# A change to a kernel

A Trainium2 kernel in raw Bass. Each change is traced through the code before it is run; then its result is given, and at the end why.

## The inputs

From the reference program:

~~~python
D_MODEL = 1024
BATCH = 1
SEQ = 512
DEPTH = 2
MEM_LEN = 256
D_FF = 2816
CONV_CH = 256
CONV_W = 31
SC_CH = 256
SC_W = 3
N_HEADS = 8
HEAD_DIM = 64
ATT_W = N_HEADS * HEAD_DIM
IDX_HEADS = 4
IDX_DIM = 64
TOPK_MAX = 256
Q_BLOCK = 128
ROPE_THETA = 10000.0
XA_HEADS = 4
XA_DIM = D_MODEL // XA_HEADS
MIX_W = CONV_CH + SC_CH + ATT_W
SPLIT_SIZES = (CONV_CH, CONV_CH,
               SC_CH, SC_CH, SC_CH,
               ATT_W, ATT_W, ATT_W,
               IDX_HEADS * IDX_DIM, IDX_DIM, IDX_HEADS)
N_IN = sum(SPLIT_SIZES)
SPLIT_POINTS = tuple(int(v) for v in np.cumsum(SPLIT_SIZES)[:-1])
IDX_SCALE = (IDX_HEADS ** -0.5) * (IDX_DIM ** -0.5)
RET_HEADS = 4
RET_QK_DIM = 64
RET_V_DIM = 128
RET_CHUNK = 128
DIFF_HEADS = 4
DIFF_HEAD_DIM = 64
DIFF_V_DIM = 2 * DIFF_HEAD_DIM
FFN_HIDDEN = ((int(math.ceil(8 * D_MODEL / 3)) + 255) // 256) * 256
NORM_EPS = 1e-6
RET_Q_W = RET_HEADS * RET_QK_DIM
RET_V_W = RET_HEADS * RET_V_DIM
DIFF_V_W = DIFF_HEADS * DIFF_V_DIM
def setup_inputs(seed=0):
    out = dict(first_inputs(seed))
    for name, value in second_inputs(seed + 1).items():
        if name != "x":
            out[name + "_2"] = value
    return out
def setup_inputs(seed=0):
    import zlib
    import numpy as np
    out = dict(_drawn_inputs(seed))
    spreads = {}
    factors = {'ffn1_norm': 3.291,
     'conf_ln_g': 4.903,
     'conf_ln_b': 4.841,
     'xa_norm': 8.0,
     'mem_norm': 8.0,
     'ffn2_norm': 5.337,
     'final_norm': 3.314,
     'ret_norm_2': 17.005,
     'diff_norm_2': 12.894,
     'ffn_norm_2': 2.979,
     'final_norm_2': 8.119}
    for name, (base, spread) in spreads.items():
        noise = np.random.default_rng([zlib.crc32(name.encode()), seed]).standard_normal(out[name].shape)
        drawn = base * np.exp(spread * noise) if base else spread * noise
        out[name] = __import__('jax').numpy.asarray(drawn.astype(out[name].dtype))
    for name, factor in factors.items():
        out[name] = (out[name] * factor).astype(out[name].dtype)
    return out
~~~

## The kernel

This version passes the check below. Parts that the changes do not touch are left out, as marked.

~~~python
import math
from contextlib import ExitStack, contextmanager
import numpy as np
import concourse.bass as bass
from concourse import mybir
F32 = mybir.dt.float32
F32R = mybir.dt.float32r
I32 = mybir.dt.int32
ACT = mybir.ActivationFunctionType
ALU = mybir.AluOpType
AX_X = mybir.AxisListType.X
P = 128
S = 512
D = 1024
F = 2816
KT = D // P
NQ = S // P
# ... lines 18 to 23 stand in the diff
LN_EPS = 1e-5
TAPS, SC_TAPS = 31, 3
# ... lines 26 to 36 left out
G_FFN1, G_FINAL, G_MIX, G_XA, G_MEM, G_FFN2, G_ATTN2, G_FINAL2, G_FFNN2 = 0, 16, 24, 40, 56, 72, 88, 104, 112
G_DW, G_DWB = 128, 252
G_JOINT = 280
# ... lines 40 to 52 left out
R_SLOTS = [12, 13, 14, 15, 18, 19, 20, 21]
R_HEADS = {16: (0, 1), 22: (2, 3)}
# ... lines 55 to 60 stand in the diff
O_WQ = O_OUT + 8
O_KV = O_WQ + 8
O_WO = O_KV + 16
O_FFN2 = O_WO + 8
N_L1 = O_FFN2 + N_FFN
O2_OUT = 24
O2_FFN = O2_OUT + 8
# ... lines 68 to 104 left out
class At:
    def __init__(self, base, i=0):
        self.base, self.i = base, i
        self.slot, self.no, self.turn = base % RING, base + 4 * i, base // RING + i
    def plus(self, c):
        return At(self.base + c, self.i)
def swapped(n, c):
    return c if (n - c % 2) % RING < 3 else c ^ 1
class Chain:
    def __init__(self, sem):
        self.sem, self.base, self.k = sem, 0, 0
    def done(self, eng, ins):
        ins.then_inc(self.sem, 1)
        self.k += 1
        eng.wait_ge(self.sem, self.base + self.k)
    @contextmanager
    def loop(self, eng, start, end, per):
        base, k = self.base, self.k
        with eng.Fori(start, end) as i:
            self.base = base + (i - start) * per
            yield i
            assert self.k == k + per, f"per should be {self.k - k}"
        self.base, self.k = base, k + per * (end - start)
def two_blocks(nc, A, out):
    ctx = ExitStack()
    with ctx:
        def sb(name, shape, dt=F32):
            return ctx.enter_context(nc.sbuf_tensor(name, shape, dt))
        def sem(name):
            return ctx.enter_context(nc.semaphore(name))
        x = sb("x", [P, KT * S])
        raw = sb("raw", [P, RING, CH])
        w_hi, w_lo = sb("w_hi", [P, RING, CH], F32R), sb("w_lo", [P, RING, CH], F32R)
        const = sb("const", [P, C_N])
        par = sb("par", [P, G_N])
# ... lines 140 to 146 stand in the diff
        spare = sb("spare", [P, 4 * KT * S])
        U_HI, U_LO, H_HI = 0, KT, 2 * KT
        bank = [ctx.enter_context(nc.psum_tensor(f"bank{i}", [P, S], F32)) for i in range(8)]
# ... lines 150 to 157 left out
        def view(at, n):
            return mem[:, at:at + n]
        def tile(t, k, n=1):
            if isinstance(k, int):
                return t[:, k * S:(k + n) * S]
            return t[:, bass.ds(k * S, n * S)]
        def col(k):
            return par[:, k:k + 1] if isinstance(k, int) else par[:, bass.ds(k, 1)]
        def f32(ap):
            return ap.bitcast(F32)
# ... lines 168 to 170 left out
        y_buf = [view(13572, S), view(14084, S)]
        square, diag = y_buf
        last_square = view(15108, S)
        rope_t = view(14596, S)
# ... lines 175 to 180 stand in the diff
        def pair_of(i):
            return early_s[i] if i < 3 else pair_s[i % 4]
        px = [tile(spare, U_HI + 4 + i)[:, 0:MEM] for i in range(4)]
        q_t, k_t, v_t = view(0, 2048), view(2048, 2048), view(4096, 2048)
        work = [view(6144 + WTILES[t], P * (t + 1)) for t in range(NQ)]
# ... lines 186 to 242 left out
        raw_in = [sem(f"raw_in{i}") for i in range(RING)]
# ... lines 244 to 247 left out
        rounded = sem("rounded")
        split = sem("split")
# ... lines 250 to 255 stand in the diff
        x_set, x_tr = sem("x_set"), sem("x_tr")
        par_tr, par_set, tab_set, pool_set = sem("par_tr"), sem("par_set"), sem("tab_set"), sem("pool_set")
        tab_sin, lam_exp = sem("tab_sin"), sem("lam_exp")
        f_tanh, f_prod, f_rounded, f_ready = sem("f_tanh"), sem("f_prod"), sem("f_rounded"), sem("f_ready")
# ... lines 260 to 288 left out
        block = ctx.enter_context(nc.Block())
        @block.sync
        def _(sp_e):
            def load(p, w, l, k0, kn, c, width=P):
                sp_e.wait_ge(split, p.no + 1)
# ... lines 294 to 307 stand in the diff
                with sp_e.Fori(0, chunks // 4) as i:
                    for j in range(4):
                        load(At(n + j, i), W[name], l, 0, KT, (i * 4 + (first + (swapped(n + j, j) if values else j))) * P)
            sp_e.dma_start(const[:, 0:2 * P], A["consts"][:, 0:2 * P]).then_inc(first_in, 16)
            sp_e.dma_start(par_in[0:2 * KT, 0:P], A["ffn1_norm"].rearrange("l (i c) -> (l i) c", c=P)).then_inc(first_in, 16)
            for t in range(NQ):
                sp_e.dma_start(x_in[:, t * D:(t + 1) * D], A["x"][0, t * P:(t + 1) * P, :]).then_inc(x_landed[t], 16)
# ... lines 315 to 318 left out
            sp_e.wait_ge(pool_set, 1)
# ... lines 320 to 323 left out
            for name, t, r in rows:
# ... lines 325 to 331 left out
                sp_e.dma_start(par_in[r:r + src.shape[0], t * P:(t + 1) * P], src).then_inc(par_in_set, 16)
            sp_e.dma_start(pos_i, A["positions"].to_broadcast([P, S])).then_inc(setup_in, 16)
            for i, name in enumerate(("lambda_q1_2", "lambda_k1_2", "lambda_q2_2", "lambda_k2_2")):
                sp_e.dma_start(lam_in[:, i * P:(i + 1) * P],
                               A[name].rearrange("(o l) d -> o (l d)", o=1).to_broadcast([P, P])).then_inc(setup_in, 16)
# ... lines 337 to 343 stand in the diff
                    if c == 9:
                        sp_e.wait_ge(roped, ROPES * l + 1)
                        sp_e.dma_start(k_idx[64:P, :], k_idx[0:64, :]).then_inc(k_low, 16)
                load_plain(n + O_OUT, l, "w_out", 8)
                sp_e.wait_ge(o_ready, PV1 * l + 4)
                sp_e.dma_start(mem_in.rearrange("p (t d) -> p t d", t=2),
                               A["mem"][0].rearrange("(t p) d -> p t d", p=P)).then_inc(mem_landed, 16)
                load_plain(n + O_WQ, l, "xa_wq", 8)
# ... lines 352 to 364 stand in the diff
            sp_e.wait_ge(stored, 16 * NQ)
        @block.tensor
        def _(pe):
            mm = nc.tensor.matmul
            def chunk(p, rhs_hi, rhs_lo, kn=KT, last=None, n=S, ks=None, order=None, to=None, after=None):
                order = order or range(kn)
                ks = ks or order
                if ks[0] == order[0]:
                    pe.wait_ge(split, p.no + RING + 1)
                    if after is None:
                        pe.wait_ge(taken, p.no + 1)
                    elif after is not FREE:
                        pe.wait_ge(taken, after + RING + 1)
# ... lines 378 to 387 left out
                if ks[-1] == order[-1]:
                    ins.then_inc(tiles, 1)
# ... lines 390 to 401 left out
            def spread(q):
                pe.wait_ge(stat_diag, q + 1)
                mm(bank[7][:, :], ones, diag, start=True, stop=True).then_inc(stat_bc, 1)
            def first_two(p, q, j, **kw):
# ... lines 406 to 408 left out
                chunk(p, u_hi, u_lo, last=last if j == 0 else None)
                if j == 0 and q and q != 8:
# ... lines 411 to 416 stand in the diff
                    pe.wait_ge(x_set, 16 + k - 1)
# ... lines 418 to 420 left out
            def ffn(n, q, f, end=False):
                for g, (f0, fn) in enumerate(F_GROUPS):
                    if g == 0:
                        if not q:
                            for k in range(KT):
                                pe.wait_ge(u_ready, k + 1)
                                chunk(At(n), u_hi, u_lo, ks=range(k, k + 1))
                        for j in range(0 if q else 1, 4):
                            if not q:
                                pe.wait_ge(x_set, j + 1)
                            first_two(At(n + j), q, j)
                            if not q and j == 1:
                                pe.wait_ge(x_set, KT)
                                pe.wait_ge(par_in_set, 16 * 15)
                                for t in range(3):
                                    ins = nc.tensor.transpose(bank[6][:, t * P:(t + 1) * P], par_in[:, t * P:(t + 1) * P], ident)
                                ins.then_inc(par_tr, 1)
# ... lines 438 to 445 stand in the diff
                        for k in range(KT):
                            chunk(At(n + k), h_hi, h_lo, kn=fn, last=(f_ready, F_TILES * f + (f0 + fn)) if k == 0 else None)
                            if k >= 2:
                                result_transpose(k - 2)
                        result_transpose(6)
                        stat(12)
                        result_transpose(7)
                        continue
                    with pe.Fori(0, 2) as i:
                        for j in range(4):
                            chunk(At(n + j, i), h_hi, h_lo, kn=fn,
                                  last=(f_ready, F_TILES * f + (f0 + fn)) if j == 0 else None)
                    n = n + 8
# ... lines 459 to 470 left out
            def values(p, hi, lo, blocks, outs, last, n=S, after=None):
                if blocks[0] == 0:
                    pe.wait_ge(split, p.no + RING + 2)
                    if after is None:
                        pe.wait_ge(taken, p.no + 2)
# ... lines 476 to 813 left out
        def _(act):
            a = nc.scalar.activation
            chain = Chain(chain_a)
            def round_weights(p, ahead=RING):
                act.wait_ge(raw_in[p.slot], (p.turn + (1 + ahead // 4)) * 16)
                if ahead:
                    act.wait_ge(tiles, p.no + 1)
                a(w_hi[:, p.slot, :], raw[:, p.slot, :], ACT.Copy).then_inc(rounded, 1)
            def finish(q, k, gain):
                a(tile(u_hi, k), tile(x, k), ACT.Copy, scale=col(gain)).then_inc(u_rounded, 1)
            def keep_rstd(q):
                act.wait_ge(stat_bc, q + 1)
                a(rstd[:, :], bank[7][:, :], ACT.Copy).then_inc(rstd_set, 1)
# ... lines 827 to 833 stand in the diff
                        act.wait_ge(taken, p.no + RING + 1)
                        a(tanh_t, gate_t, ACT.Tanh, scale=0.5).then_inc(f_tanh, 1)
# ... lines 836 to 844 stand in the diff
                        act.wait_ge(taken, n + RING + 1)
# ... lines 846 to 857 stand in the diff
                        step(p, more)
                        if end:
                            act.wait_ge(taken, p.no + RING + 1)
                            finish(q + 1, k, gain + k)
                        if end and joint:
                            a(tile(j_sq, k), tile(x, k), ACT.Square, scale=col(G_FINAL + k)).then_inc(j_squared, 1)
                    if end and not more:
                        for k in range(KT):
                            step(At(n + k), k < 4)
                            act.wait_ge(taken, n + k + RING + 1)
                            a(tile(z_in, k), tile(x, k), ACT.Copy, scale=col(gain + k)).then_inc(z_rounded, 1)
                        continue
                    with act.Fori(0, 2) as i:
                        for j in range(4):
                            down(At(n + j, i), i * 4 + j, True)
                    n = n + 8
            def plain_finish(n, q, gain):
                with act.Fori(0, 2) as i:
                    for j in range(4):
                        step(At(n + j, i))
                        act.wait_ge(taken, At(n + j, i).no + RING + 1)
                        finish(q, i * 4 + j, i * 4 + (gain + j))
            def values_stored(v0, n, c, dst, scales, to=None, more=True):
                p = At(n - c % 2)
                if c % 2:
                    act.wait_ge(tiles, p.no + 2)
                else:
                    act.wait_ge(v_mm, v0 + c // 2 + 1)
                for t in (2,) if c % 2 else (0, 1):
                    at = t * S + c // 2 * 2 * P
                    a(dst[:, at:at + 2 * P], block_at(p, t, to), ACT.Copy, scale=scales[:, t:t + 1]).then_inc(v_set, 1)
# ... lines 889 to 891 left out
            def keep_x(k):
                act.wait_ge(u_ready, k + 1)
                a(tile(x, k), bank[X_BANK[k]][:, :], ACT.Copy).then_inc(x_set, 1)
            round_weights(At(0), 0)
            act.wait_ge(par_set, 1)
            for k in range(KT):
                act.wait_ge(x_tr, k + 1)
                a(tile(u_hi, k), bank[X_BANK[k]][:, :], ACT.Copy, scale=col(G_FFN1 + k)).then_inc(u_rounded, 1)
# ... lines 900 to 911 left out
            act.wait_ge(par_set, 2)
# ... lines 913 to 917 left out
            a(sin_t[:, :], cos_t[:, :], ACT.Sin, scale=0.5)
            a(cos_half, cos_t[:, :], ACT.Sin, scale=0.5, bias=half_pi).then_inc(tab_sin, 1)
# ... lines 920 to 926 stand in the diff
                    a(work[t], work[t], ACT.Relu, scale=1e-8, bias=big).then_inc(masked, 1)
                for c in range(C_V2 + 1):
                    if c < C_V:
                        step(At(n0 + c))
# ... lines 931 to 945 left out
                    if C_Q <= p < C_V:
# ... lines 947 to 949 left out
                        if p >= C_Q + 2:
                            act.wait_ge(taken, n0 + p - 2 + RING + 1)
# ... lines 952 to 954 left out
                    if c in (C_AG, C_AG + 1):
                        act.wait_ge(taken, n0 + c + RING + 1)
                        a(y_buf[c % 2], y_buf[c % 2], ACT.Tanh, scale=0.5).then_inc(a_tanh, 1)
# ... lines 958 to 1047 left out
                for g in range(4):
                    p = At(L + O_KV + 8 + 2 * g)
                    act.wait_ge(tiles, p.no + 2)
                    a(vm[:, g * MEM:(g + 1) * MEM], bank[p.slot][:, 0:MEM], ACT.Copy).then_inc(v_set, 1)
# ... lines 1052 to 1055 left out
                for i in range(16 + LAG + 4):
                    n = i - LAG
                    if 0 <= n < 16:
# ... lines 1059 to 1062 left out
                        a(ptx[h % 2].rearrange("p (j n) -> p j n", j=2)[:, :, t * P:(t + 1) * P],
                          bank[T_BANK[n % 2]][:, 0:2 * P].rearrange("p (j n) -> p j n", n=P), ACT.Copy).then_inc(t_set, 1)
# ... lines 1065 to 1070 left out
                    if i in (8, 9):
                        step(p.plus(i - 8))
                    if n >= 4 and (n - 4) % 4 == 3:
                        h = (n - 4) // 4
                        act.wait_ge(pv_mm, PVMM1 * l + 4 + h + 1)
# ... lines 1076 to 1082 stand in the diff
                q, v0 = 8 + 2 * l, 4 + 4 * l
                s0, t0, pv0, o0 = 2 * SCORES1 + 16 * l, 2 * TRANS1 + 16 * l, 2 * PVMM1 + 16 * l, 2 * PV1 + 4 * l
                token_scale = inv if l else j_inv
                def decays(e):
                    if e:
                        act.wait_ge(r_dec, 8 * l + 4)
                    for x_ in range(2):
                        a(decay_t[x_], const[:, C_DEC:C_DEC + S], ACT.Exp, scale=LOG_GAMMA[2 * e + x_]).then_inc(dec_set, 1)
# ... lines 1091 to 1098 left out
                def d_copy(i):
# ... lines 1100 to 1102 left out
                    a(d_pt[i % 4], bank[6][:, 0:P * (i % 4 + 1)], ACT.Copy).then_inc(t_set, 1)
# ... lines 1104 to 1118 left out
                for c in range(24):
# ... lines 1120 to 1146 left out
                    if i >= 7 and i % 4 == 3:
                        h = (i - 7) // 4
                        act.wait_ge(d_tr, 4 * l + h + 1)
                        a(tile(h_hi, 4 + h), bank[6][:, :], ACT.Copy, scale=col(G_DIF + l)).then_inc(o_rounded, 1)
# ... lines 1151 to 1156 left out
                    if R_G <= c:
                        act.wait_ge(taken, L + c + RING + 1)
                        a(tanh_g[c % 2], gate_s[c - R_G], ACT.Tanh, scale=0.5).then_inc(g_tanh, 1)
# ... lines 1160 to 1165 left out
                    if c in VALUES2 and c % 2:
                        step(At(L + c - 1))
                        step(At(L + c))
                r_round(1)
                for h in (2, 3):
                    r_copy(h)
# ... lines 1172 to 1178 stand in the diff
                yt = y_out[:, t * D:(t + 1) * D]
                a(yt, yt, ACT.Copy, scale=inv[:, t:t + 1]).then_inc(y_scaled[t], 1)
        @block.vector
        def _(v):
            tt, ts, stt = nc.vector.tensor_tensor, nc.vector.tensor_scalar, nc.vector.scalar_tensor_tensor
            chain = Chain(chain_v)
            def rest_of_weights(p, ahead=RING):
                v.wait_ge(rounded, p.no + ahead + 1)
                tt(w_lo[:, p.slot, :], raw[:, p.slot, :], f32(w_hi[:, p.slot, :]), ALU.subtract).then_inc(split, 1)
            def rest(dst_hi, dst_lo, src, scale, e):
                stt(dst_lo, src, scale, f32(dst_hi), ALU.mult, ALU.subtract).then_inc(e, 1)
            def scaled(dst, p, factor=1.0, src=None):
                v.wait_ge(tiles, p.no + 1)
                stt(dst, (src or bank[p.slot])[:, :], factor, rstd[:, :], ALU.mult, ALU.mult).then_inc(taken, 1)
            def values_taken(v0, n, c, dst, scales, to=None, more=True):
                p, at = At(n - 1), 3 * S + c // 2 * 2 * P
                v.wait_ge(tiles, p.no + 2)
                v.wait_ge(v_set, v0 + c // 2 * 3 + 3)
                ts(dst[:, at:at + 2 * P], block_at(p, 3, to), scales[:, 3:4], None, ALU.mult).then_inc(taken, 2)
# ... lines 1198 to 1204 left out
            def norm_scale(q):
# ... lines 1206 to 1214 left out
                if q == 8:
                    chain.done(v, tt(j_inv, j_inv, inv, ALU.mult))
                make_diag(j_inv if q == 8 else inv, diag, stat_diag)
                if q == 8:
                    make_diag(inv, j_diag, j_diag_set)
# ... lines 1220 to 1225 stand in the diff
            def result(k):
                v.wait_ge(x_tr, 8 + k + 1)
                nc.vector.tensor_copy(y_out.rearrange("p (t d) -> p t d", t=NQ)[:, :, k * P:(k + 1) * P],
                                      bank[4 + k % 2][:, :].rearrange("p (t n) -> p t n", n=P)).then_inc(x_set, 1)
            def ffn(n, q, f, gain, factor, more=True):
                for g, (f0, fn) in enumerate(F_GROUPS):
                    def gate(p, f_at):
                        if f_at is not None:
                            v.wait_ge(f_ready, F_TILES * f + (f_at - 1) + 1)
                        v.wait_ge(tiles, p.no + 1)
                        tt(gate_t, bank[p.slot][:, :], rstd[:, :], ALU.mult).then_inc(taken, 1)
                    def up(p, f_at, h_at):
                        v.wait_ge(tiles, p.no + 1)
                        tt(up_t, bank[p.slot][:, :], rstd[:, :], ALU.mult).then_inc(taken, 1)
                        v.wait_ge(f_tanh, F_TILES * f + f_at + 1)
                        chain.done(v, stt(gate_t, tanh_t, 1.0, gate_t, ALU.add, ALU.mult))
                        tt(gate_t, gate_t, up_t, ALU.mult).then_inc(f_prod, 1)
# ... lines 1243 to 1248 stand in the diff
                            norm_scale(q)
                        v.wait_ge(rstd_set, q + 1)
                        gate(At(n), None)
                        up(At(n + 1), 0, 0)
                        rest_of_weights(At(n + 2))
# ... lines 1254 to 1265 stand in the diff
                        for k in range(KT):
                            residual(At(n + k), k, factor)
                            if k < 4:
                                rest_of_weights(At(n + k))
                            if k == KT - 1:
                                v.wait_ge(taken, n + k + RING + 1)
                                tt(last_square, tile(x, k), tile(x, k), ALU.mult).then_inc(last_squared, 1)
# ... lines 1273 to 1284 left out
            def plain_finish(n, q, gain):
                with v.Fori(0, 2) as i:
                    for j in range(4):
                        residual(At(n + j, i), i * 4 + j, 1.0)
                        rest_of_weights(At(n + j, i))
                        finish(q, i * 4 + j, i * 4 + (gain + j))
            def normalise(i, p, s_at):
                v.wait_ge(p_exp, s_at + 1)
                chain.done(v, nc.vector.reciprocal(row_inv[i % 4], row_sum[i % 4]))
# ... lines 1294 to 1299 stand in the diff
            rest_of_weights(At(0), 0)
            for k in range(KT):
                v.wait_ge(u_rounded, k + 1)
                rest(tile(u_hi, k), tile(u_lo, k), bank[X_BANK[k]][:, :], col(G_FFN1 + k), u_ready)
# ... lines 1304 to 1306 left out
            ts(var, var, 1.0 / D, EPS, ALU.mult, ALU.add).then_inc(stat_var, 1)
# ... lines 1308 to 1317 left out
            ins.then_inc(par_set, 1)
# ... lines 1319 to 1324 left out
            stt(cos_t[:, :], turns, -TWO_PI[2], ang, ALU.mult, ALU.add).then_inc(tab_set, 1)
# ... lines 1326 to 1582 left out
            for l in range(2):
# ... lines 1584 to 1614 left out
                def d_normalise(i):
                    b = i % 4
                    p0, p1 = d_s[b]
# ... lines 1618 to 1635 left out
                def gate(h):
                    v.wait_ge(g_tanh, 4 * l + h + 1)
                    chain.done(v, stt(gate_s[h], tanh_g[h % 2], 1.0, gate_s[h], ALU.add, ALU.mult))
# ... lines 1639 to 1710 left out
        def _(pool):
            tt, ts = nc.gpsimd.tensor_tensor, nc.gpsimd.tensor_scalar
            chain = Chain(chain_p)
            def add_square(k):
                chain.done(pool, tt(square, tile(x, k), tile(x, k), ALU.mult))
                tt(sumsq, sumsq, square, ALU.add).then_inc(sq_sum, 1)
            def clear_sum():
                chain.done(pool, nc.gpsimd.memset(sumsq, 0.0))
            def squares(n, q):
                pool.wait_ge(taken, n + RING + 1)
# ... lines 1721 to 1723 left out
                with chain.loop(pool, 0, 2, 8 if q == 8 else 4) as i:
                    for j in range(4):
# ... lines 1726 to 1728 left out
                        pool.wait_ge(taken, At(n + j, i).no + RING + 1)
# ... lines 1730 to 1733 left out
            def norm_inv(q):
                pool.wait_ge(stat_var, q + 1)
# ... lines 1736 to 1741 stand in the diff
            nc.gpsimd.memset(big, BIG).then_inc(pool_set, 1)
            pool.wait_ge(pool_set, 3)
            norm_inv(0)
# ... lines 1745 to 1750 stand in the diff
                for i in range(2):
                    ins = nc.gpsimd.memset(a_pad[i][:, 0:PAD], 0.0)
                ins.then_inc(pads, 1)
                for c in range(4, N_IN1):
                    for n in taps_at(c):
# ... lines 1756 to 1760 left out
                        tt(conv[n % 2], conv[n % 2], tap_t[n % 4], ALU.add).then_inc(tap_added, 1)
                pool.wait_ge(taken, n0 + C_Q + RING)
                pool.wait_ge(tap_added, ADDED * (l + 1))
                for c in range(2):
# ... lines 1765 to 1769 left out
                    tt(yb_t[c], yb_t[c], b_gate[c], ALU.mult).then_inc(y_made, 1)
                    pool.wait_ge(y_made, 2 * l + c + 1)
                for c in range(2):
                    pool.wait_ge(ln_cent, 2 * l + c + 1)
                    tt(y_buf[c], conv[c], conv[c], ALU.mult).then_inc(ln_sq, 1)
                pool.wait_ge(ln_v, l + 1)
                tt(ln_inv, ln_var, minus_half[:, 0:NQ], ALU.pow).then_inc(ln_i, 1)
                squares(L + O_OUT, 4 * l + 2)
                norm_inv(4 * l + 2)
                pool.wait_ge(mem_sq, 2 * l + 2)
                chain.done(pool, ts(mem_var, mem_var, 1.0 / D, EPS, ALU.mult, ALU.add))
# ... lines 1781 to 1786 stand in the diff
                L = L2_AT[l]
                turned = from_slot(L + O2_OUT)
                if l:
                    norm_inv(8 + 2 * l)
                def power(var_, c, ready, count, e):
                    pool.wait_ge(ready, count)
                    tt(var_[:, c], var_[:, c], minus_half[:, c], ALU.pow).then_inc(e, 1)
# ... lines 1794 to 1797 left out
                    power(d_var, slice(4 * h, 4 * h + 4), d_var_set, 4 * l + h + 1, d_inv_set)
# ... lines 1799 to 1804 stand in the diff
                    clear_sum()
                    for k in range(KT - 1):
                        pool.wait_ge(taken, n + k + RING + 1)
# ... lines 1808 to 1813 left out
INPUTS = [
    "x", "mem", "positions", "ffn1_norm", "ffn1_w_gate", "ffn1_w_up", "ffn1_w_down", "mix_norm", "w_in", "conf_dw",
    "conf_dw_b", "conf_ln_g", "conf_ln_b", "sc_dw", "w_out", "xa_norm", "mem_norm", "xa_wq", "xa_wkv", "xa_wo",
    "ffn2_norm", "ffn2_w_gate", "ffn2_w_up", "ffn2_w_down", "final_norm", "attn_norm_2", "w_in_2", "ret_norm_2",
    "lambda_q1_2", "lambda_k1_2", "lambda_q2_2", "lambda_k2_2", "diff_norm_2", "w_out_2", "ffn_norm_2",
    "w_gate_2", "w_up_2", "w_down_2", "final_norm_2",
]
# ... lines 1821 to 1827 stand in the diff
           for name, a in arrays.items()}
# ... lines 1829 to 1832 left out
~~~

## The check

Each version is built for the chip and then run in the instruction-level simulator with its race detector on. The run must end, and the outputs must be finite and agree with the reference within bounds. A version can fail by a data race, a semaphore race, a deadlock, NaN or inf, wrong values, a read of memory that it has not written, or a refusal by the build. The simulator fills memory that was never written with NaN and refuses most reads of bytes that still belong to an earlier tile.

## Change 1, to the kernel above

~~~diff
--- before.py
+++ after.py
@@ -18,6 +18,8 @@
 MEM = 256
 RING = 4
 CH = KT * P
+HC = CH // 2
+HS = S // 2
 BIG = 1e30
 TAKEN = -3e38
 EPS = 1e-6
@@ -55,6 +57,11 @@
 R_BACK = {20: (0, 1)}
 F_GROUPS = [(0, 8), (8, 8), (16, 6)]
 F_TILES = F // P
+FAST = {3: 0, 4: 1, 7: 2, 9: 3, 11: 4}
+FAST_PAIRS = 10
+FAST_AT = [-1, 3, 7, 10]
+S1, S3, S2, S4 = range(4)
+T1, T3, T2, T4 = range(4)
 N_FFN = 2 * F_TILES + KT * len(F_GROUPS)
 O_MIX = N_FFN
 O_OUT = O_MIX + len(IN1)
@@ -140,7 +147,13 @@
         cos_t, sin_t = sb("cos_t", [P, S]), sb("sin_t", [P, S])
         rstd = sb("rstd", [P, S])
         small = sb("small", [P, 128])
+        with ExitStack() as operands:
+            before_t = operands.enter_context(nc.sbuf_tensor("before_t", [P, 5 * S], F32))
+            t_hi, t_lo = (operands.enter_context(nc.sbuf_tensor(n, [P, 4, KT // 2, HS], F32R)) for n in ("t_hi", "t_lo"))
         mem = sb("mem", [P, 16140])
+        with ExitStack() as operands:
+            sum_hi, sum_lo = (operands.enter_context(nc.sbuf_tensor(n, [P, 4 * HC], F32R)) for n in ("sum_hi", "sum_lo"))
+        sums = sb("sums", [P, 8 * HC])
         with ExitStack() as operands:
             u_hi, u_lo, h_hi, h_lo = (
                 operands.enter_context(nc.sbuf_tensor(n, [P, KT * S], F32R)) for n in ("u_hi", "u_lo", "h_hi", "h_lo"))
@@ -175,6 +188,11 @@
         sumsq = rope_t
         conv = [view(15108, S), view(15620, S)]
         gate_t, tanh_t, up_t = view(0, S), view(S, S), view(2 * S, S)
+        kept, part_2, part_3 = view(3 * S, S), view(4 * S, HS), view(4 * S + HS, HS)
+        w_sum = view(10752, 4 * HC)
+        u_half = sums.rearrange("p (k s n) -> p k s n", s=2, n=HS)
+        t_sum = [u_half[:, 0:4, 0, :], u_half[:, 0:4, 1, :], u_half[:, 4:8, 1, :], u_half[:, 4:8, 0, :]]
+        t_sign = [1.0, 1.0, -1.0, 1.0]
         pair_s = [[tile(spare, U_HI + 2 * b + i) for i in range(2)] for b in range(4)]
         early_s = [[spare[:, S * k + at:S * k + at + P * (i + 1)] for k, at in to]
                    for i, to in enumerate((((H_HI, 0), (H_HI, P)), ((H_HI + 1, 0), (H_HI + 1, 2 * P)), ((3 * KT, 0), (3 * KT + 1, 0))))]
@@ -250,6 +268,9 @@
         tiles = sem("tiles")
         taken = sem("taken")
         u_rounded, u_ready = sem("u_rounded"), sem("u_ready")
+        t_src, t_made, t_rounded, t_split = sem("t_src"), sem("t_made"), sem("t_rounded"), sem("t_split")
+        s_made, s_rounded, s_split = sem("s_made"), sem("s_rounded"), sem("s_split")
+        w_mm, w_kept = sem("w_mm"), sem("w_kept")
         sq_sum, last_squared = sem("sq_sum"), sem("last_squared")
         stat_mm, stat_var, stat_inv, stat_diag, stat_bc, rstd_set = (
             sem(n) for n in ("stat_mm", "stat_var", "stat_inv", "stat_diag", "stat_bc", "rstd_set"))
@@ -294,14 +315,18 @@
                 dst = raw[:, p.slot, 0:kn * P].rearrange("p (k n) -> p k n", n=P)[:, :, 0:width]
                 cols = slice(c, c + width) if isinstance(c, int) else bass.ds(c, width)
                 sp_e.dma_start(dst, w[l, :, k0:k0 + kn, cols]).then_inc(raw_in[p.slot], 16)
-            def load_ffn(n, l, gate, up, down, ahead=0):
-                for f0, fn in F_GROUPS:
-                    with sp_e.Fori(0 if f0 else ahead, fn // 2) as i:
+            def load_ffn(n, l, gate, up, down, ahead=0, fast=None):
+                for g, (f0, fn) in enumerate(F_GROUPS):
+                    for i in range(0 if f0 else ahead, fn // 2):
                         for j in range(4):
+                            if j == 2 and fast is not None:
+                                sp_e.wait_ge(s_made, i + 2 + FAST_PAIRS * fast + FAST_AT[g])
                             load(At(n + j, i), W[up if j % 2 else gate], l, 0, KT, (i * 2 + (f0 + j // 2)) * P)
                     n = n + 2 * fn
                     with sp_e.Fori(0, 2) as i:
                         for j in range(4):
+                            if j == 2 and fast is not None:
+                                sp_e.wait_ge(s_made, 2 + FAST_PAIRS * fast + FAST_AT[g + 1])
                             load(At(n + j, i), W[down], l, f0, fn, (i * 4 + j) * P)
                     n = n + 8
             def load_plain(n, l, name, chunks, first=0, values=False):
@@ -337,7 +362,7 @@
             sp_e.dma_start(const[:, 2 * P:C_N], A["consts"][:, 2 * P:C_N]).then_inc(setup_in, 16)
             for l in range(2):
                 n = L1_AT[l]
-                load_ffn(n, l, "ffn1_w_gate", "ffn1_w_up", "ffn1_w_down", ahead=1 - l)
+                load_ffn(n, l, "ffn1_w_gate", "ffn1_w_up", "ffn1_w_down", ahead=1 - l, fast=FAST.get(4 * l))
                 for c in range(N_IN1):
                     first, width = IN1[c if c < C_V else C_V + swapped(n + O_MIX + c, c - C_V)]
                     load(At(n + O_MIX + c), W["w_in"], l, 0, KT, first, width)
@@ -352,13 +377,13 @@
                 load_plain(n + O_KV, l, "xa_wkv", 8)
                 load_plain(n + O_KV + 8, l, "xa_wkv", 8, first=8, values=True)
                 load_plain(n + O_WO, l, "xa_wo", 8)
-                load_ffn(n + O_FFN2, l, "ffn2_w_gate", "ffn2_w_up", "ffn2_w_down")
+                load_ffn(n + O_FFN2, l, "ffn2_w_gate", "ffn2_w_up", "ffn2_w_down", fast=FAST[4 * l + 3])
             for l in range(2):
                 n = L2_AT[l]
                 for c in range(24):
                     load(At(n + c), W["w_in_2"], l, 0, KT, IN2[c] * P)
                 load_plain(n + O2_OUT, l, "w_out_2", 8)
-                load_ffn(n + O2_FFN, l, "w_gate_2", "w_up_2", "w_down_2")
+                load_ffn(n + O2_FFN, l, "w_gate_2", "w_up_2", "w_down_2", fast=FAST[9 + 2 * l])
             for t in (0, 2, 1, 3):
                 sp_e.wait_ge(y_scaled[t], 1)
                 sp_e.dma_start(out[0, t * P:(t + 1) * P, :], y_out[:, t * D:(t + 1) * D]).then_inc(stored, 16)
@@ -411,6 +436,39 @@
                     stat(q)
                 if j == 1 and q and q != 8:
                     spread(q)
+            def product(o, w, rhs):
+                for k in range(KT // 2):
+                    (wh, wl), (rh, rl) = w(k), rhs(k)
+                    mm(o, wh, rh, start=k == 0, stop=False)
+                    mm(o, wh, rl, start=False, stop=False)
+                    ins = mm(o, wl, rh, start=False, stop=k == KT // 2 - 1)
+                return ins
+            def fast_pair(p, m, fast):
+                p1 = p.plus(1)
+                m1, m5 = bank[p.slot][:, 0:HS], bank[p.slot][:, HS:S]
+                m2, m3 = bank[p1.slot][:, 0:HS], bank[p1.slot][:, HS:S]
+                m6, m7, m4 = (bank[RING + i][:, 0:HS] for i in range(3))
+                def plain_w(slot, half):
+                    return lambda k: tuple(w[:, slot, half * HC + k * P:half * HC + (k + 1) * P] for w in (w_hi, w_lo))
+                def summed_w(j):
+                    return lambda k: tuple(w[:, j * HC + k * P:j * HC + (k + 1) * P] for w in (sum_hi, sum_lo))
+                def plain_u(half, tokens):
+                    return lambda k: tuple(u[:, (4 * half + k) * S + tokens * HS:(4 * half + k) * S + (tokens + 1) * HS]
+                                           for u in (u_hi, u_lo))
+                def summed_u(j):
+                    return lambda k: (t_hi[:, j, k, :], t_lo[:, j, k, :])
+                pe.wait_ge(split, p.no + RING + 1)
+                pe.wait_ge(taken, p1.no + 1)
+                product(m1, plain_w(p.slot, 0), plain_u(0, 0))
+                product(m2, plain_w(p.slot, 1), plain_u(1, 0)).then_inc(tiles, 1)
+                pe.wait_ge(t_split, 4 * (fast + 1))
+                pe.wait_ge(s_split, m + 2)
+                product(m5, summed_w(S1), summed_u(T1)).then_inc(w_mm, 1)
+                product(m6, summed_w(S2), summed_u(T2)).then_inc(w_mm, 1)
+                product(m3, summed_w(S4), plain_u(1, 1)).then_inc(w_mm, 1)
+                product(m7, summed_w(S3), summed_u(T3)).then_inc(w_mm, 1)
+                pe.wait_ge(split, p1.no + RING + 1)
+                product(m4, plain_w(p1.slot, 1), summed_u(T4)).then_inc(tiles, 1)
             def result_transpose(k):
                 pe.wait_ge(z_rounded, k + 1)
                 if k >= 2:
@@ -438,8 +496,10 @@
                             if not q and j == 2:
                                 spread(0)
                     with pe.Fori(1 if g == 0 else 0, fn // 2) as i:
-                        for j in range(4):
+                        for j in range(2 if q in FAST else 4):
                             chunk(At(n + j, i), u_hi, u_lo)
+                        if q in FAST:
+                            fast_pair(At(n + 2, i), i + (FAST_PAIRS * FAST[q] + FAST_AT[g]), FAST[q])
                     n = n + 2 * fn
                     pe.wait_ge(f_ready, F_TILES * f + f0 + fn - 2)
                     if end and g == len(F_GROUPS) - 1:
@@ -827,7 +887,15 @@
             def step(p, more=True):
                 if more:
                     round_weights(p)
-            def ffn(n, q, f, gain, more=True, joint=False):
+            def plain_sources(q, gain):
+                for k in range(KT):
+                    ins = a(tile(sums, k), tile(x, k), ACT.Copy, scale=col(gain + k))
+                ins.then_inc(t_src, 1)
+            def round_summed(q, j):
+                act.wait_ge(t_made, 4 * FAST[q] + j + 1)
+                a(t_hi[:, j], t_sum[j], ACT.Copy, scale=t_sign[j]).then_inc(t_rounded, 1)
+            def ffn(n, q, f, gain, more=True, joint=False, own=None):
+                fast = FAST.get(q)
                 for g, (f0, fn) in enumerate(F_GROUPS):
                     def pair(p, f_at, h_at):
                         step(p)
@@ -836,9 +904,31 @@
                         step(p.plus(1))
                         act.wait_ge(f_prod, F_TILES * f + f_at + 1)
                         a(tile(h_hi, h_at), gate_t, ACT.Copy).then_inc(f_rounded, 1)
+                    def fast_pairs(p, m, f_at, h_at):
+                        q2, q3 = p.plus(2), p.plus(3)
+                        act.wait_ge(t_split, 4 * (fast + 1))
+                        act.wait_ge(s_made, m + 3)
+                        act.wait_ge(w_mm, m * 4 + 4)
+                        a(sum_hi[:, :], w_sum, ACT.Copy).then_inc(s_rounded, 1)
+                        step(p)
+                        act.wait_ge(taken, p.no + RING + 1)
+                        a(tanh_t, gate_t, ACT.Tanh, scale=0.5).then_inc(f_tanh, 1)
+                        step(p.plus(1))
+                        act.wait_ge(f_prod, F_TILES * f + f_at + 1)
+                        a(tile(h_hi, h_at), gate_t, ACT.Copy).then_inc(f_rounded, 1)
+                        step(q2)
+                        act.wait_ge(w_mm, m * 4 + 5)
+                        a(kept, bank[q2.slot][:, :], ACT.Copy).then_inc(w_kept, 1)
+                        act.wait_ge(taken, q2.no + RING + 1)
+                        a(tanh_t, gate_t, ACT.Tanh, scale=0.5).then_inc(f_tanh, 1)
+                        step(q3)
+                        act.wait_ge(f_prod, F_TILES * f + f_at + 2)
+                        a(tile(h_hi, h_at + 1), gate_t, ACT.Copy).then_inc(f_rounded, 1)
                     if g == 0:
                         if q:
                             step(At(n))
+                        if fast is not None:
+                            plain_sources(q, own)
                         step(At(n + 1))
                         if q:
                             keep_rstd(q)
@@ -846,12 +936,26 @@
                         a(tanh_t, gate_t, ACT.Tanh, scale=0.5).then_inc(f_tanh, 1)
                         act.wait_ge(f_prod, F_TILES * f + 1)
                         a(tile(h_hi, 0), gate_t, ACT.Copy).then_inc(f_rounded, 1)
-                        pair(At(n + 2), 1, 1)
-                        if not q:
-                            act.wait_ge(par_set, 3)
+                        if fast is None:
+                            pair(At(n + 2), 1, 1)
+                            if not q:
+                                act.wait_ge(par_set, 3)
+                        else:
+                            step(At(n + 2))
+                            act.wait_ge(taken, n + 2 + RING + 1)
+                            a(tanh_t, gate_t, ACT.Tanh, scale=0.5).then_inc(f_tanh, 1)
+                            for j in (T1, T3, T2):
+                                round_summed(q, j)
+                            step(At(n + 3))
+                            act.wait_ge(f_prod, F_TILES * f + 2)
+                            a(tile(h_hi, 1), gate_t, ACT.Copy).then_inc(f_rounded, 1)
+                            round_summed(q, T4)
                     with act.Fori(1 if g == 0 else 0, fn // 2) as i:
-                        for jj in range(2):
-                            pair(At(n + 2 * jj, i), i * 2 + (f0 + jj), i * 2 + jj)
+                        if fast is None:
+                            for jj in range(2):
+                                pair(At(n + 2 * jj, i), i * 2 + (f0 + jj), i * 2 + jj)
+                        else:
+                            fast_pairs(At(n, i), i + (FAST_PAIRS * fast + FAST_AT[g]), i * 2 + f0, i * 2)
                     n = n + 2 * fn
                     end = g == len(F_GROUPS) - 1
                     def down(p, k, more):
@@ -920,7 +1024,7 @@
             for l in range(2):
                 L = L1_AT[l]
                 turned = from_slot(L + O_OUT)
-                ffn(L, 4 * l, 2 * l, G_MIX + 8 * l)
+                ffn(L, 4 * l, 2 * l, G_MIX + 8 * l, own=G_FFN1 + 8 * l)
                 n0, q, r0 = L + O_MIX, 4 * l + 1, ROPES * l
                 def mask_of(t):
                     act.wait_ge(topped, 3 * l + t)
@@ -1076,7 +1180,7 @@
                         for d in range(2):
                             a(tile(h_hi, 2 * h + d), turned[(2 * h + d + 1) % 3][:, :], ACT.Copy).then_inc(o_rounded, 1)
                 plain_finish(L + O_WO, 4 * l + 3, G_FFN2 + 8 * l)
-                ffn(L + O_FFN2, 4 * l + 3, 2 * l + 1, G_JOINT if l else G_FFN1 + 8, joint=l == 1)
+                ffn(L + O_FFN2, 4 * l + 3, 2 * l + 1, G_JOINT if l else G_FFN1 + 8, joint=l == 1, own=G_FFN2 + 8 * l)
             for l in range(2):
                 L = L2_AT[l]
                 turned = from_slot(L + O2_OUT)
@@ -1172,7 +1276,7 @@
                 for h in (2, 3):
                     r_round(h)
                 plain_finish(L + O2_OUT, 9 + 2 * l, G_FFNN2 + 8 * l)
-                ffn(L + O2_FFN, 9 + 2 * l, 4 + l, G_ATTN2 + 8 * (l + 1), more=l == 0)
+                ffn(L + O2_FFN, 9 + 2 * l, 4 + l, G_ATTN2 + 8 * (l + 1), more=l == 0, own=G_FFNN2 + 8 * l)
             act.wait_ge(stat_inv, 13)
             act.wait_ge(x_set, 24)
             for t in range(2):
@@ -1220,6 +1324,12 @@
             def finish(q, k, gain):
                 v.wait_ge(u_rounded, k + 8 * q + 1)
                 rest(tile(u_hi, k), tile(u_lo, k), tile(x, k), col(gain), u_ready)
+            def rest_of_sums(m):
+                v.wait_ge(s_rounded, m + 1)
+                tt(sum_lo[:, :], w_sum, f32(sum_hi[:, :]), ALU.subtract).then_inc(s_split, 1)
+            def rest_of_summed(q, j):
+                v.wait_ge(t_rounded, 4 * FAST[q] + j + 1)
+                stt(t_lo[:, j], t_sum[j], t_sign[j], f32(t_hi[:, j]), ALU.mult, ALU.subtract).then_inc(t_split, 1)
             def residual(p, k, factor):
                 v.wait_ge(tiles, p.no + 1)
                 stt(tile(x, k), bank[p.slot][:, :], factor, tile(x, k), ALU.mult, ALU.add).then_inc(taken, 1)
@@ -1243,6 +1353,29 @@
                         rest_of_weights(p)
                         v.wait_ge(f_rounded, F_TILES * f + f_at + 1)
                         rest(tile(h_hi, h_at), tile(h_lo, h_at), gate_t, 1.0, f_ready)
+                    def fast_gate(p, m, f_at):
+                        v.wait_ge(w_kept, m + 1)
+                        v.wait_ge(w_mm, m * 4 + 6)
+                        tt(part_2, bank[RING][:, 0:HS], kept[:, 0:HS], ALU.add)
+                        v.wait_ge(f_ready, F_TILES * f + f_at)
+                        v.wait_ge(w_mm, m * 4 + 7)
+                        chain.done(v, tt(gate_t, bank[p.plus(1).slot][:, :], kept, ALU.add))
+                        chain.done(v, tt(gate_t[:, HS:S], gate_t[:, HS:S], part_2, ALU.add))
+                        tt(gate_t, gate_t, rstd[:, :], ALU.mult).then_inc(taken, 1)
+                    def fast_up(p, m, f_at, h_at):
+                        v.wait_ge(w_mm, m * 4 + 8)
+                        chain.done(v, tt(part_3, bank[RING + 1][:, 0:HS], part_2, ALU.add))
+                        stt(up_t[:, HS:S], part_3, -1.0, kept[:, HS:S], ALU.mult, ALU.subtract)
+                        v.wait_ge(tiles, p.no + 1)
+                        chain.done(v, stt(up_t[:, 0:HS], part_3, -1.0, bank[RING + 2][:, 0:HS], ALU.mult, ALU.subtract))
+                        tt(up_t, up_t, rstd[:, :], ALU.mult).then_inc(taken, 1)
+                        v.wait_ge(f_tanh, F_TILES * f + f_at + 1)
+                        chain.done(v, stt(gate_t, tanh_t, 1.0, gate_t, ALU.add, ALU.mult))
+                        tt(gate_t, gate_t, up_t, ALU.mult).then_inc(f_prod, 1)
+                        rest_of_weights(p)
+                        v.wait_ge(f_rounded, F_TILES * f + f_at + 1)
+                        rest(tile(h_hi, h_at), tile(h_lo, h_at), gate_t, 1.0, f_ready)
+                    fast = FAST.get(q)
                     if g == 0:
                         rest_of_weights(At(n))
                         if q:
@@ -1254,12 +1387,27 @@
                         gate(At(n + 2), 1)
                         if not q:
                             tables()
+                        if fast is not None:
+                            for j in (T1, T3, T2):
+                                rest_of_summed(q, j)
                         up(At(n + 3), 1, 1)
-                    with chain.loop(v, 1 if g == 0 else 0, fn // 2, 2) as i:
-                        for jj in range(2):
-                            rest_of_weights(At(n + 2 * jj, i))
-                            gate(At(n + 2 * jj, i), i * 2 + (f0 + jj))
-                            up(At(n + 2 * jj + 1, i), i * 2 + (f0 + jj), i * 2 + jj)
+                        if fast is not None:
+                            rest_of_summed(q, T4)
+                    with chain.loop(v, 1 if g == 0 else 0, fn // 2, 2 if fast is None else 6) as i:
+                        if fast is None:
+                            for jj in range(2):
+                                rest_of_weights(At(n + 2 * jj, i))
+                                gate(At(n + 2 * jj, i), i * 2 + (f0 + jj))
+                                up(At(n + 2 * jj + 1, i), i * 2 + (f0 + jj), i * 2 + jj)
+                        else:
+                            m = i + (FAST_PAIRS * fast + FAST_AT[g])
+                            gate(At(n, i), i * 2 + f0)
+                            rest_of_weights(At(n, i))
+                            rest_of_sums(m)
+                            up(At(n + 1, i), i * 2 + f0, i * 2)
+                            rest_of_weights(At(n + 2, i))
+                            fast_gate(At(n + 2, i), m, i * 2 + (f0 + 1))
+                            fast_up(At(n + 3, i), m, i * 2 + (f0 + 1), i * 2 + 1)
                     n = n + 2 * fn
                     end = g == len(F_GROUPS) - 1
                     if end and not more:
@@ -1294,6 +1442,9 @@
                 ts(p, p, row_inv[i % 4], None, ALU.mult).then_inc(p_norm, 1)
             v.sem_inc(split, RING)
             v.sem_inc(taken, RING)
+            v.sem_inc(s_made, 2)
+            v.sem_inc(s_split, 1)
+            v.sem_inc(w_mm, 4)
             v.wait_ge(par_tr, 1)
             nc.vector.tensor_copy(par[:, 0:2 * KT], bank[3][:, 0:2 * KT]).then_inc(par_set, 1)
             v.wait_ge(par_set, 1)
@@ -1736,6 +1887,34 @@
                 if q == 8:
                     chain.done(pool, tt(j_inv, j_var, minus_half[:, 0:NQ], ALU.pow))
                 tt(inv, var, minus_half[:, 0:NQ], ALU.pow).then_inc(stat_inv, 1)
+            def fast_sums(n, q):
+                fast = FAST[q]
+                pool.wait_ge(t_src, fast + 1)
+                b11, b12, b22, b21 = t_sum
+                ins = tt(b11, b11, b12, ALU.subtract)
+                ins.then_inc(t_made, 1)
+                pool.wait_ge(t_made, 4 * fast + 1)
+                tt(b12, b22, b12, ALU.subtract).then_inc(t_made, 1)
+                pool.wait_ge(t_made, 4 * fast + 2)
+                tt(b22, b22, b11, ALU.add).then_inc(t_made, 1)
+                pool.wait_ge(t_made, 4 * fast + 3)
+                tt(b21, b22, b21, ALU.subtract).then_inc(t_made, 1)
+                def part(j):
+                    return w_sum[:, j * HC:(j + 1) * HC]
+                for g, (f0, fn) in enumerate(F_GROUPS):
+                    with chain.loop(pool, 1 if g == 0 else 0, fn // 2, 2) as i:
+                        p, m = At(n + 2, i), i + (FAST_PAIRS * fast + FAST_AT[g])
+                        p1 = p.plus(1)
+                        a11, a12 = raw[:, p.slot, 0:HC], raw[:, p.slot, HC:CH]
+                        a21, a22 = raw[:, p1.slot, 0:HC], raw[:, p1.slot, HC:CH]
+                        pool.wait_ge(s_split, m + 1)
+                        pool.wait_ge(raw_in[p.slot], (p.turn + 1) * 16)
+                        pool.wait_ge(raw_in[p1.slot], (p1.turn + 1) * 16)
+                        tt(part(S3), a11, a21, ALU.add)
+                        chain.done(pool, tt(part(S1), a21, a22, ALU.add))
+                        chain.done(pool, tt(part(S2), part(S1), a11, ALU.add))
+                        tt(part(S4), part(S2), a12, ALU.add).then_inc(s_made, 1)
+                    n = n + 2 * fn + 8
             nc.gpsimd.memset(par_in[:, 2 * P:3 * P], 0.0).then_inc(pool_set, 1)
             nc.gpsimd.memset(minus_half, -0.5).then_inc(pool_set, 1)
             nc.gpsimd.memset(half_pi, math.pi / 2).then_inc(pool_set, 1)
@@ -1745,6 +1924,8 @@
             for l in range(2):
                 L = L1_AT[l]
                 turned = from_slot(L + O_OUT)
+                if l:
+                    fast_sums(L, 4)
                 squares(L + N_FFN - 8, 4 * l + 1)
                 r0, n0 = ROPES * l, L + O_MIX
                 norm_inv(4 * l + 1)
@@ -1781,6 +1962,7 @@
                 tt(mem_inv, mem_var, minus_half[:, 0:2], ALU.pow).then_inc(mem_i, 1)
                 squares(L + O_WO, 4 * l + 3)
                 norm_inv(4 * l + 3)
+                fast_sums(L + O_FFN2, 4 * l + 3)
                 squares(L + O_FFN2 + N_FFN - 8, 4 * l + 4)
                 norm_inv(4 * l + 4)
             for l in range(2):
@@ -1799,6 +1981,7 @@
                 power(r_var, slice(8, 16), r_var_set, 2 * l + 2, r_inv_set)
                 squares(L + O2_OUT, 9 + 2 * l)
                 norm_inv(9 + 2 * l)
+                fast_sums(L + O2_FFN, 9 + 2 * l)
                 if l:
                     n = L + O2_FFN + N_FFN - 8
                     pool.wait_ge(taken, n + RING + 1)
@@ -1821,7 +2004,7 @@
 def kernel(**inputs):
     import concourse.bacc as bacc
     from concourse.bass_utils import run_bass_kernel_spmd as run
-    nc = bacc.Bacc("TRN2", target_bir_lowering=False, num_devices=1)
+    nc = bacc.Bacc("TRN2", target_bir_lowering=False, num_devices=1, dynamic_dma_scratch_size=256)
     arrays = {f"in_{name}": np.ascontiguousarray(inputs[name]) for name in INPUTS}
     arrays["in_consts"] = constants()
     aps = {name[3:]: nc.dram_tensor(name, a.shape, mybir.dt.from_np(a.dtype), kind="ExternalInput").ap()
~~~

### Trace

1. Hunks in order.
- Constants `HC`=512, `HS`=256, `FAST`, `FAST_AT`, S/T indices.
- SBUF: `before_t`, `t_hi`, `t_lo` (freed scope, before `mem`); `sum_hi`, `sum_lo` (freed scope), then `sums`.
- Views of `mem`: `kept`, `part_2`, `part_3`, `w_sum`; `t_sum` views of `sums`.
- Nine new semaphores.
- SP: `load_ffn` unrolled, waits on `s_made`.
- PE: `product`, `fast_pair`; banks of slots p, p+1, and 4, 5, 6.
- ACT: `plain_sources`, `round_summed`, `fast_pairs`.
- DVE: `rest_of_sums`, `rest_of_summed`, `fast_gate`, `fast_up`, pre-increments.
- Pool: `fast_sums`.
- Builder: DMA scratch 256.

2. Space, in bytes per partition. x 16384, raw/w_hi/w_lo 49152, cos/sin/rstd 6144, small 512, mem 64560, sums 16384 (new), spare 65536: 218672. `const` and `par` sizes are left out; 229376 − 256 − 218672 leaves at most 10448 for them. The total cannot be formed, and the old layout with 16 KiB scratch has about the same margin (new: +16384 used, +16128 freed).

3. Aliasing. `t_hi` covers mem floats 2560..6656, `t_lo` 6656..10752, and `w_sum` starts at 10752 and ends at 12800, below `y_buf` at 13572. `part_3` ends at 2560. No overlap. `sum_hi` covers `sums` 0..2048 and `sum_lo` 2048..4096, so both overlay `t_sum`. Is `t_sum` dead before `sum_hi` is written? `fast_pairs` opens with `act.wait_ge(t_split, 4 * (fast + 1))`, and `sum_lo` follows `s_rounded`. In the other direction, `plain_sources` of the next fast FFN comes after `step(At(n))`, which waits on `tiles` far beyond the last `summed_w` read.

4. Algebra. Let W0=[a11,a12] be the gate and W1=[a21,a22] the up weights. The plain Winograd weight sums are s1=a21+a22, s2=s1−a11, s3=a11−a21, s4=a12−s2. The code adds throughout: S3=a11+a21, S1=a21+a22, S2=S1+a11, S4=S2+a12. With c=−a21 and d=−a22: s1'=c+d=−S1, s2'=−S2, s3'=a11−c=S3, s4'=a12+S2=S4. The scheme therefore computes the product with −W1.
The token side has T1=b11−b12=−t1 and T3=b22−b12=t3. The third op gives b22+b11−b12=t2, which the sign −1 stores as −t2. T4=t2−b21=t4.
So m5=S1·T1=s1'·t1, m6=s2'·t2, m3=s4'·b22, m7=s3'·t3, and m4=a22·t4=−(d·t4).
- Gate first half: bank[p1][0:HS]+kept[0:HS]=m2+m1, correct.
- Gate second half: m3+m5+(m6+m1)=C12, correct.
- `part_3`=m7+m6+m1=U3. C22'=U3+m5, and up=−U3−m5=−C22', correct.
- C21'=U3−d·t4=U3+m4, and up=−U3−m4, correct.
The signs hold. `plain_u(1,1)` is b22, and `t_sum` order [b11, b12, b22, b21] matches the unpacking.

5. Pair index m. Group 0 runs i=1..3, giving m=0,1,2. Group 1 runs i=0..3, giving 3..6. Group 2 runs i=0..2, giving 7..9. That is ten pairs. `s_made` starts at 2, so pair m done gives m+3, which matches ACT's wait. `s_split` starts at 1: Pool's m+1 means split m−1 is done, and PE's m+2 means split m is done. `w_mm` starts at 4, so m5, m6, m3, m7 give 4m+5..4m+8, matching ACT's and DVE's waits; ACT's 4m+4 means the previous m7 is done.

6. SP waits. The load at (i, j=2) overwrites the raw slot used by pair m−1 and waits for m+2, which is pair m−1 done. For g=0, i=0 the wait is 10·fast+1, and for i=1 it is 10·fast+2; both are met by earlier FFNs or by the pre-increment. The down loop waits 2+10·fast+FAST_AT[g+1], that is 5, 9 and 12, the last pair of each group. Slot j=3 is issued after the same wait. No cycle arises: load m needs `split` of chunk p−4 and sums m−1.

7. Cycle through ACT's head wait? At trip i ACT waits for `s_made` m+3 before `step(p)`. Pool needs raw for chunks p+2 and p+3. Their loads need `split` ≥ p.no+3 and p.no+4, the splits made in the previous trip by `rest_of_weights(At(n + 2, i))` and inside `fast_up`. Those precede, so nothing blocks. The own wait of DVE `rest_of_sums(m)` needs only ACT's first instruction of the trip.

8. PSUM. `fast_pair` waits `taken` ≥ p1.no+1, so chunks p−4 and p−3 are consumed. That `taken` comes after DVE's reads of banks 4, 5, 6 in the previous `fast_gate` and `fast_up`, through `chain.done`. ACT reads bank[q2] after 4m+5, when m1 and m5 are both finished, and PE does not write that bank again in the pair. DVE reads bank p1 after 4m+7. Banks 4 and 5 are each read after their own count, and bank 6 after `tiles`. The `start=True` of m5 clears written-bits of the whole bank but not data, as the Trainium skill page "PSUM — Partial Sum Buffer" states, and m1's group is already complete. Each DVE op has one PSUM input. `step(q2)` waits `tiles` q2.no+1, given by m2, the last reader of `w_hi[p.slot]`; `step(q3)` waits on m4.

9. `taken` timing. In `fast_gate`, `taken` for p is raised after `w_kept`, so the next write to bank p is ordered after ACT's copy. Is `kept` overwritten at m+1 while `stt(up_t[:, HS:S], ..., kept...)` still reads it? ACT first waits on `f_prod` of later tiles, raised by later DVE instructions, so it is not.

10. Same-engine neighbours on DVE. `part_2` is written without an increment and read two ops later, after `chain.done` on the intervening op. The page "VectorE: DVE Perf Modes" says a semaphore or one intervening op removes the stale read. `up_t[:, HS:S]` is covered in the same way by the following chained op. The count per trip is up 1, fast_gate 2, fast_up 3, total 6, as declared. In `fast_up` the chained `stt(gate_t, tanh_t, ...)` reads `gate_t` after `f_tanh`, which follows `taken`. `tt(gate_t, gate_t, up_t)` follows a chained op placed after the `up_t` scale.

11. Pool and ACT neighbours. Each dependent Pool op waits (`t_made`, `chain.done`), two chained per trip as declared. `part(S3)` has no increment of its own and relies on the later increments. Each core finishes its share of it before the later ops. WAR on `b12`/`b22` is ordered by the `t_made` waits. ACT reads T2 after count 3, while Pool's fourth op only reads b22. `t_src` is raised by the last of eight ACT copies on a FIFO queue.

12. Earlier users of mem. `t_hi`, `t_lo` and `w_sum` overlay attention buffers of earlier phases, whose lines are left out. The new writes follow `t_src`, which follows `tiles` in the FFN. `plain_sources` reads x after ACT's `finish` waits on `taken`. Banks 4 to 6 are used in left-out lines. The first `fast_pair` comes six chunks into the FFN.

13. Weighing. Counts, signs and bank orders agree on the printed lines, and no fault follows from them. The riskiest new access is the `sum_hi` write over `t_sum`, closed by `act.wait_ge(t_split, 4 * (fast + 1))`. The remaining risk lies in the space margin, rounding within the bounds, and overlays on unprinted buffers. The version is expected to pass.

Verdict before the run: it passes the check (chance of passing: 66 in 100).

### Result

The version passed the check. It also gave the right result on a Trainium2 chip.

## Why change 1 passed

A near version failed with a data race:

~~~text
PsumBankConflict: PSUM bank conflict (core 0): DVE READ(bank4) and the earlier PE WRITE(bank4) both use PSUM bank 4, partitions 0-31, and nothing orders them: the earlier instruction is PE instruction #3775 and engine DVE is only synchronized with PE instructions through #3751.
Prior Instruction I-5815 :  PE Matmult out=[dt.float32@bank4_set+256:[[512, 128], [1, 256]]] in=[dt.float32r@t_hi_set+1792:[[4096, 128], [1, 256]], dt.float32r@sum_lo_set+896:[[2048, 128], [1, 128]]] start_tensor_calc=False stop_tensor_calc=True tile_size=(128, 128) tile_position=(0, 0)  update:S[w_mm]++1
[cut]
~~~

From that version to this one:

~~~diff
--- before.py
+++ after.py
@@ -448,6 +448,5 @@
                 m1, m5 = bank[p.slot][:, 0:HS], bank[p.slot][:, HS:S]
                 m2, m3 = bank[p1.slot][:, 0:HS], bank[p1.slot][:, HS:S]
-                m6, m7 = bank[RING][:, 0:HS], bank[RING][:, HS:S]
-                m4 = bank[RING + 1][:, 0:HS]
+                m6, m7, m4 = (bank[RING + i][:, 0:HS] for i in range(3))
                 def plain_w(slot, half):
                     return lambda k: tuple(w[:, slot, half * HC + k * P:half * HC + (k + 1) * P] for w in (w_hi, w_lo))
@@ -1366,8 +1365,8 @@
                     def fast_up(p, m, f_at, h_at):
                         v.wait_ge(w_mm, m * 4 + 8)
-                        chain.done(v, tt(part_3, bank[RING][:, HS:S], part_2, ALU.add))
+                        chain.done(v, tt(part_3, bank[RING + 1][:, 0:HS], part_2, ALU.add))
                         stt(up_t[:, HS:S], part_3, -1.0, kept[:, HS:S], ALU.mult, ALU.subtract)
                         v.wait_ge(tiles, p.no + 1)
-                        chain.done(v, stt(up_t[:, 0:HS], part_3, -1.0, bank[RING + 1][:, 0:HS], ALU.mult, ALU.subtract))
+                        chain.done(v, stt(up_t[:, 0:HS], part_3, -1.0, bank[RING + 2][:, 0:HS], ALU.mult, ALU.subtract))
                         tt(up_t, up_t, rstd[:, :], ALU.mult).then_inc(taken, 1)
                         v.wait_ge(f_tanh, F_TILES * f + f_at + 1)
~~~

The tightest place is PSUM in `fast_pair`, where DVE reads one product while PE writes the next. The Trainium skill page "PSUM — Partial Sum Buffer" gives the rule: two engines in one bank and quadrant collide even on disjoint columns.

The line that keeps it right is `m6, m7, m4 = (bank[RING + i][:, 0:HS] for i in range(3))`, which gives banks 4, 5 and 6.

The near version had `m6, m7 = bank[RING][:, 0:HS], bank[RING][:, HS:S]`. `fast_gate` reads `bank[RING][:, 0:HS]` after `v.wait_ge(w_mm, m * 4 + 6)`, which covers m5 and m6 only; m7 finishes at 4m+8.

The message names the write: `bank4_set+256` (second half), `t_hi_set+1792` (T3·1024+3·256) and `sum_lo_set+896` (S3·512+3·128), the last matmul of m7. The read is likely the `part_2` add: #3775 − #3751 = 24, the 12 matmuls each of m3 and m7.

That read and wait also stand in the passing version, protected because within `fast_pair` only m6 writes bank 4. `fast_up` now reads bank 5 after 4m+8 and bank 6 after `tiles`. The shared banks are safe: `kept` is copied after 4m+5 (m1, m5), and bank p1 is read after 4m+7 (m2, m3). The near version on a chip: not run.

The trace in hindsight. Step 8 decided it: banks 4 and 5 are each read after their own `w_mm` count, bank 6 after `tiles`.

Step 7 is false in "`split` ≥ p.no+3 and p.no+4, the splits made in the previous trip by `rest_of_weights(At(n + 2, i))` and inside `fast_up`". With `split` starting at `RING` and refilling four chunks ahead, those two calls bring it to p.no+7 and p.no+8; the needed values come one trip earlier. The no-deadlock finding stands.

Steps 2 and 12 rested on left-out lines (`const`, `par`, attention overlays, uses of banks 4 to 6). The pass settles space, overlays and rounding.

To carry over. When a change packs several matmul results into PSUM banks, check for each ScalarE or VectorE read that its wait covers every TensorE write to that bank that can be in flight, including writes to other columns.
